# A change to a kernel

A Trainium2 kernel in Tile. Each change is traced through the code before it is run; then its result is given, and at the end why.

## The inputs

From the reference program:

~~~python
D_MODEL = 1024
BATCH = 1
SEQ = 256
DEPTH = 2
N_A_LAYERS = DEPTH // 2
N_B_LAYERS = DEPTH - N_A_LAYERS
A_CHUNK = 128
A_GROUPS = 8
A_WIDTH = 2 * D_MODEL
A_GROUP_DIM = A_WIDTH // A_GROUPS
B_HEADS = 16
B_HEAD_DIM = D_MODEL // B_HEADS
B_BLOCK = 256
B_TOPK = 3
B_QCHUNK = 32
N_EXPERTS = 64
TOP_K = 8
N_GROUPS = 8
TOPK_GROUPS = 4
EXPERT_DIM = 256
SHARED_DIM = 256
ROUTED_SCALE = 2.5
MOE_ROW_BLOCK = 128
RMS_EPS = 1e-6
LN_EPS = 1e-5
NEG_INF = -1e30
DEPTH_2 = 4
N_MIXERS = 3
BLOCK = 128
ROPE_THETA = 10000.0
NORM_EPS = 1e-6
A_HEADS = 8
A_HEAD_DIM = D_MODEL // (2 * A_HEADS)
A_V_DIM = 2 * A_HEAD_DIM
A_IN = 4 * A_HEADS * A_HEAD_DIM + A_HEADS * A_V_DIM
B_HEAD_DIM_2 = D_MODEL // B_HEADS
B_IN = 3 * B_HEADS * B_HEAD_DIM_2
C_HEADS = 16
C_KV_HEADS = 2
C_GROUP = C_HEADS // C_KV_HEADS
C_HEAD_DIM = 64
WINDOW = 128
C_IN = (C_HEADS + 2 * C_KV_HEADS) * C_HEAD_DIM
ROPE_DIM = 64
FFN_HIDDEN = -(-8 * D_MODEL // (3 * 256)) * 256
N_A = (DEPTH_2 + 2) // 3
def setup_inputs(seed=0):
    out = dict(first_inputs(seed))
    for name, value in second_inputs(seed + 1).items():
        if name != "x":
            out[name + "_2"] = value
    return out
def setup_inputs(seed=0):
    import zlib
    import numpy as np
    out = dict(_drawn_inputs(seed))
    spreads = {}
    factors = {'norm_mix': 6.261,
     'a_b_in': 4.754,
     'a_ln_g': 8.0,
     'a_ln_b': 8.0,
     'a_b_s': 5.034,
     'kv_norm': 8.0,
     'kv_ada_b': 2.694,
     'c_sinks_2': 4.524,
     'norm_ffn': 5.451,
     'moe_bias': 4.111}
    for name, (base, spread) in spreads.items():
        noise = np.random.default_rng([zlib.crc32(name.encode()), seed]).standard_normal(out[name].shape)
        drawn = base * np.exp(spread * noise) if base else spread * noise
        out[name] = __import__('jax').numpy.asarray(drawn.astype(out[name].dtype))
    for name, factor in factors.items():
        out[name] = (out[name] * factor).astype(out[name].dtype)
    return out
~~~

## The kernel

This version passes the check below. Parts that the changes do not touch are left out, as marked.

~~~python
# ... lines 1 to 5 stand in the diff
from numpy import float32 as np_f32
F32 = mybir.dt.float32
F32R = mybir.dt.float32r
BF16 = mybir.dt.bfloat16
I32 = mybir.dt.int32
AF = mybir.ActivationFunctionType
OP = mybir.AluOpType
AX = mybir.AxisListType
D = 1024
S = 256
NE = 64
RMS_EPS = 1e-6
# ... lines 18 to 27 stand in the diff
DENSE = 2
CLASSES = [(128, 10), (64, 20), (32, 32)]
CAPS = [S] * DENSE + [c for c, n in CLASSES for _ in range(n)]
def place_order():
# ... lines 32 to 37 left out
    return [x for _, _, x in sorted(out)]
class Net:
    def __init__(self, ctx, tc, ins, out, taps=None, upto=None):
        self.tc, self.nc, self.i, self.out = tc, tc.nc, ins, out
        self.upto = upto
# ... lines 43 to 49 stand in the diff
    def phase(self, tags, banks, small=False):
        self.stack.close()
        self.ps = self.stack.enter_context(self.tc.tile_pool(name="ps", bufs=1, space=bass.MemoryType.PSUM,
                                                             reuse_waits="tile"))
        self.banks = banks
        self.pp = self.stack.enter_context(self.tc.tile_pool(name="pp", bufs=1, reuse_waits="tile"))
        self.rp = self.stack.enter_context(self.tc.tile_pool(name="rp", bufs=1, reuse_waits="tile")) if small else None
        self.tags = tags
        self.nload = 0
    def T(self, tag, shape, dt=F32):
        return self.pp.tile([128] + list(shape), dt, name=tag, tag=tag, bufs=self.tags[tag])
    def ts(self, n, p=128, dt=F32):
        return self.sm.tile([p, n], dt, name="sm", tag="sm", padded_shape=[128, 8])
    def col(self):
        return self.colp.tile([128, 8], F32, name="col", tag="col")
    def pw(self, tag, shape=(512,)):
        return self.ps.tile([128] + list(shape), F32, name=tag, tag=tag, bufs=self.banks[tag])
    def consts(self):
        nc, c = self.nc, self.cst
        it = self.T("a1", [128], I32)
        nc.gpsimd.iota(it, pattern=[[1, 128]], base=0, channel_multiplier=-1)
        self.ident = c.tile([128, 128], F32, name="ident")
        nc.vector.tensor_scalar(self.ident, it, 0.0, None, op0=OP.is_equal)
        self.gt = c.tile([128, 128], F32, name="gt")
        nc.vector.tensor_scalar(self.gt, it, 0.0, None, op0=OP.is_gt)
        self.le = c.tile([128, 128], F32, name="le")
        nc.vector.tensor_scalar(self.le, it, 0.0, None, op0=OP.is_le)
# ... lines 77 to 83 left out
        nc.gpsimd.iota(self.io, pattern=[[1, S]], base=0, channel_multiplier=0,
# ... lines 85 to 88 left out
        self.mhalf = c.tile([128, 2], F32, name="mhalf")
# ... lines 90 to 98 stand in the diff
        for j, src in enumerate(srcs):
            self.nc.sync.dma_start(t if len(srcs) == 1 else t[:, j], src)
        return t
    def parts(self, f, h, l):
        self.nc.scalar.copy(h, f)
        self.nc.vector.tensor_sub(l, f, h.bitcast(F32))
# ... lines 105 to 111 stand in the diff
        self.nc.gpsimd.dma_start(t, src.rearrange("(p k) -> p k", k=8))
        return t
    def bc(self, src, n):
        return bass.AP(tensor=src.tensor, offset=src.offset, ap=[[0, 128], [1, n]])
    def row(self, tag, src, n):
        t = self.T(tag, [n])
        self.nc.gpsimd.dma_start(t, self.bc(src, n))
        return t
    def rstd(self, srcs, n, eps):
        nc = self.nc
        ss = self.ts(len(srcs))
        for j, s in enumerate(srcs):
            junk = self.T("j", [s.shape[1]], BF16)
            nc.scalar.activation(junk, s, AF.Square, scale=1.0 / math.sqrt(n), accum_out=ss[:, j:j + 1])
        r, a = self.ts(1), self.ts(1)
        if len(srcs) == 2:
            nc.vector.tensor_scalar(a, ss[:, 0:1], ss[:, 1:2], eps, op0=OP.add, op1=OP.add)
        else:
            nc.vector.tensor_scalar(a, ss, eps, None, op0=OP.add)
        nc.gpsimd.tensor_tensor(r, a, self.mhalf[:, 0:1], op=OP.pow)
        return r
    def norm_row(self, x):
        r = self.rstd([x], D, RMS_EPS)
        xn = self.T("kx", [D])
        self.nc.vector.tensor_scalar(xn, x, r, None, op0=OP.mult)
        return xn
# ... lines 138 to 150 left out
    def to_T(self, xn, *mods):
        h = [(self.T("h4", [8, 128], F32R), self.T("h4", [8, 128], F32R)) for _ in mods]
        for n, ks, f in self.rows_to(xn, mods, lambda n, ks: self.T("n2", [4, 128])):
            self.parts(f, h[n][0][:, ks], h[n][1][:, ks])
        return h
    def to_full(self, xn, g, sh):
        hf = self.T("a8", [8, S])
# ... lines 158 to 166 left out
    def units_of(self, w, c0, n):
        wv = w.rearrange("(p k) n -> p k n", k=8)
        kn = 2048 // n
        return [self.load(wv[:, kn * j:kn * j + kn, c0:c0 + n], [kn, n]) for j in range(8 // kn)]
    def proj_rows(self, h, units, n, tag="A"):
        ws = [self.split(u) for u in units]
        kn = 8 // len(units)
        ps = [self.pw(tag), self.pw(tag)]
        for t in range(2):
            for k in range(8):
                hw, lw = ws[k // kn]
                if len(hw.shape) == 4:
                    wk = hw[:, :, k % kn, :], lw[:, :, k % kn, :]
                    o = ps[t][:, 0:n].rearrange("p (a b) -> p a b", a=2)
                else:
                    wk = hw[:, k % kn, :], lw[:, k % kn, :]
                    o = ps[t][:, 0:n]
                self.mm3(o, (h[t][0][:, k], h[t][1][:, k]), wk, k == 0, k == 7)
# ... lines 185 to 203 stand in the diff
        nc = self.nc
# ... lines 205 to 207 left out
        nc.scalar.activation(sc, cc, AF.Silu)
        self.crep = self.cst.tile([128, 8, 32], F32, name="crep")
        nc.vector.tensor_copy(self.crep, sc[:, :, None].to_broadcast([128, 8, 32]))
    def ada_steps(self, w, b, n, kind, res):
        nc = self.nc
        st = {}
        def unit(half, j):
# ... lines 215 to 222 left out
            c0 = n * D + half * 512
# ... lines 224 to 227 left out
                nc.tensor.matmul(st["ps"][32 * g:32 * g + 32], self.crep[:, 4 * j + g], t[:, g],
                                 start=j == 0, stop=j == 1)
# ... lines 230 to 232 left out
            nc.vector.tensor_copy(row, st["ps"])
# ... lines 234 to 252 left out
        self.wT = self.T("wT", [8, 128])
# ... lines 254 to 273 left out
        st = self.sm.tile([128, 2, 4, 6], F32, name="bst", tag="bst", bufs=1)
# ... lines 275 to 324 left out
        it = [(tuple((yh[:, m], yl[:, m]) for m in range(2)), self.out_unit(i["a_w_out"][0], u))
              for u, (yh, yl) in enumerate(y)]
        accs = self.accs()
# ... lines 328 to 333 left out
        for half in range(2):
# ... lines 335 to 338 left out
    def swiglu_full(self, hf, wg, wu, wd, out):
        nc = self.nc
        a = self.T("n2", [2, S])
        for m in range(2):
            ps = self.pw("G", (2, S))
            ms = slice(128 * m, 128 * m + 128)
            for q, w in enumerate((wg, wu)):
                for k in range(8):
                    nc.tensor.matmul(ps[:, q], w[:, k, ms], hf[:, k], start=k == 0, stop=k == 7)
            nc.scalar.activation(a[:, m], ps[:, 0], AF.Silu)
            nc.vector.tensor_mul(a[:, m], a[:, m], ps[:, 1])
        for t in range(2):
            for half in range(2):
                cs = slice(512 * half, 512 * half + 512)
                ps = self.pw("Y")
                for m in range(2):
                    nc.tensor.matmul(ps, a[:, m, 128 * t:128 * t + 128], wd[:, m, cs], start=m == 0, stop=m == 1)
                out(t, cs, ps)
# ... lines 357 to 359 left out
        rt = {}
# ... lines 361 to 364 left out
        ps = self.pw("X", (8, NE))
# ... lines 366 to 424 left out
        nc.vector.tensor_reduce(s2, wt, axis=AX.X, op=OP.add)
# ... lines 426 to 429 left out
        wk = rp.tile([128, 2, NE], F32, name="wk", tag="wk")
        pt = self.pw("X", (4, 128))
# ... lines 432 to 436 left out
        pr = self.pw("X", (8, NE))
# ... lines 438 to 442 left out
        pp = self.pw("X", (8, NE))
# ... lines 444 to 457 left out
        wo = rp.tile([128, 2, NE], F32, name="wo", tag="wo")
# ... lines 459 to 485 left out
    def expert_w(self, li, e):
        i = self.i
        def one(w, kk):
            src = w[li, bass.ds(e, 1)]
            return src.rearrange("o (p k) n -> p (o k) n", k=8) if kk == 8 else \
                src.rearrange("o (m p) n -> p (o m) n", p=128)
        return (lambda: self.load(one(i["moe_w_gate"], 8), [8, 256]),
                lambda: self.load(one(i["moe_w_up"], 8), [8, 256]),
# ... lines 494 to 502 stand in the diff
        n = len(groups) * 128
        P = self.T("n2", [2, S], F32R)
        for b, (r0, cap) in enumerate(groups):
            m = 128 // cap
# ... lines 507 to 511 left out
        xg = self.T("xg", [8, S])
        for k in range(0, 8, 2):
            ps = self.pw("X", (2, S))
            for kk in range(2):
                for t in range(2):
                    for q, x in enumerate((xh, xl)):
                        nc.tensor.matmul(ps[:, kk, 0:n], x[:, t, bass.ds(k + kk, 128, step=8)], P[:, t, 0:n],
                                         start=t == 0 and q == 0, stop=t == 1 and q == 1)
# ... lines 520 to 526 stand in the diff
        w = [self.expert_w(li, self.rank_id(r0 + j)) for j in range(m)]
# ... lines 528 to 534 left out
        tw = self.ts(4)
# ... lines 536 to 540 left out
        pt = self.T("a1", [S], F32R)
# ... lines 542 to 549 left out
        a = self.T("a1", [256])
        nc.scalar.activation(a, gu[:, 0], AF.Silu)
        nc.vector.tensor_mul(a, a, gu[:, 1])
        pT = self.pw("C", (4, 128))
        for f in range(2):
# ... lines 555 to 561 stand in the diff
            for f in range(2):
# ... lines 563 to 571 stand in the diff
                ps = self.pw("Y")
# ... lines 573 to 579 stand in the diff
        nc.vector.memset(self.low8, 1.0)
        nc.gpsimd.affine_select(self.low8, self.low8, pattern=[[1, 8], [-1, 8]], compare_op=OP.is_gt, fill=0.0,
# ... lines 582 to 584 left out
        while j < NE:
            n = j
            while n < NE and CAPS[n] == CAPS[j]:
# ... lines 588 to 590 left out
        p = self.pw("X", (8, NE))
# ... lines 592 to 611 stand in the diff
        nl = len(late)
        done = 0
        for n, x in enumerate(order):
# ... lines 615 to 637 stand in the diff
            e = nc.sync.value_load(rt["oid"][0:1, 0, bass.ds(j, 1)], min_val=0, max_val=NE - 1)
            r = nc.vector.value_load(rt["oid"][0:1, 1, bass.ds(j, 1)], min_val=0, max_val=NE - 1)
# ... lines 640 to 646 stand in the diff
        nc.vector.tensor_copy(self.ib, self.ident)
        self.mc = c.tile([128, 128], BF16, name="mc")
        nc.vector.memset(self.mc, 0.0)
        nc.gpsimd.affine_select(self.mc, self.mc, pattern=[[-1, 128]], compare_op=OP.is_ge, fill=NEG,
                                base=0, channel_multiplier=1)
        self.mw = c.tile([128, 128], BF16, name="mw")
        nc.vector.memset(self.mw, 0.0)
        nc.gpsimd.affine_select(self.mw, self.mw, pattern=[[1, 128]], compare_op=OP.is_gt, fill=NEG,
                                base=0, channel_multiplier=-1)
        z = c.tile([128, 3, 128], F32, name="mstk")
        nc.vector.memset(z, -1.0)
        for b in (0, 2):
# ... lines 659 to 664 stand in the diff
        nc.gpsimd.dma_start(pi, self.i["positions_2"][0].rearrange("(t p) -> p t", p=128))
        pf = c.tile([128, 2], F32, name="posf")
        nc.vector.tensor_copy(pf, pi)
        inv = self.T("a1", [32])
# ... lines 669 to 676 left out
        for off, add in ((0.25, math.pi / 2), (0.0, 0.0)):
# ... lines 678 to 690 left out
        self.rope = c.tile([128, 2, 2, 2, 64], F32, name="rope")
# ... lines 692 to 707 left out
        ps = self.pw("C", (4, 128))
# ... lines 709 to 711 left out
    def rows(self, ps, t, rope, s):
# ... lines 713 to 715 left out
        else:
            self.nc.scalar.activation(r, ps[t], AF.Copy, scale=1.0 if s else 0.125)
        return self.rows_T(r, 4)
    def k_T(self, ps, rope):
        k = self.T("kx", [4, S])
# ... lines 721 to 743 stand in the diff
            nc.tensor.matmul(ps[:, 0], self.ib, self.mc, start=False, stop=False, skip_group_check=True)
# ... lines 745 to 747 left out
            pss.append(ps)
# ... lines 749 to 753 left out
        n2 = nm.rearrange("p (a b) -> p a b", b=2)
# ... lines 755 to 759 left out
        for a in range(2):
            nc.scalar.activation(sm[:, a, 0], pss[a][:, 0], AF.Exp, bias=nm[:, 2 * a:2 * a + 1],
                                 accum_out=su[:, 2 * a:2 * a + 1])
# ... lines 763 to 773 left out
        ps = self.pw("C", (4, 128))
# ... lines 775 to 788 left out
    def softmax_pair(self, c, kT, vs, win, out, sink=None):
        nc = self.nc
        sm = self.T("sm", [2, 3, 128])
        su = self.softmax(c, kT, win, sm, sink)
        rs = self.ts(4)
        nc.vector.reciprocal(rs, su)
        for a in range(2):
            nc.vector.tensor_scalar(sm[:, a, 0], sm[:, a, 0], rs[:, 2 * a:2 * a + 1], None, op0=OP.mult)
# ... lines 797 to 809 stand in the diff
            nc.tensor.matmul(ps[:, 2], kT[:, 128:256], q[:, 128:256], start=False, stop=False, skip_group_check=True)
            z = ps[:, 0:3]
            le = self.T("sm", [2, 3, 128])
            l, e = le[:, 0], le[:, 1]
            nc.vector.tensor_scalar(l, z, 0.0, None, op0=OP.max)
            nc.vector.scalar_tensor_tensor(e, l, -2.0, z, op0=OP.mult, op1=OP.add)
            nc.scalar.activation(e, e, AF.Exp)
            nc.scalar.activation(e, e, AF.Ln, bias=1.0)
            nc.vector.tensor_add(l, l, e)
            nc.vector.tensor_mul(l, l, self.mstk)
            st.append((ps, fl, z, l))
        yield
        for ps, fl, z, l in st:
# ... lines 823 to 826 left out
            p = self.T("pt", [3, 128])
            nc.scalar.activation(p, z, AF.Exp)
            for b in (0, 2):
# ... lines 830 to 836 stand in the diff
        sm = self.T("sm", [2, 3, 128])
        su = self.softmax(c, kT, False, sm)
        rs, f = self.ts(4), self.ts(2)
        nc.vector.reciprocal(rs, su)
        nc.vector.scalar_tensor_tensor(f, rs[:, 2:4], lam, su[:, 0:2], op0=OP.mult, op1=OP.mult)
        nc.vector.scalar_tensor_tensor(sm[:, 0, 0], sm[:, 1, 0], f[:, 0:1], sm[:, 0, 0], op0=OP.mult, op1=OP.add)
# ... lines 843 to 849 stand in the diff
        nc.tensor.matmul(o[:, 1], p[:, 2], v[:, 1], start=False, stop=True)
        ss, a, r = self.ts(2), self.ts(2), self.ts(2)
        on = self.T("a1", [2, 128])
        for t in range(2):
            nc.scalar.activation(on[:, t], o[:, t], AF.Square, scale=rs[:, t:t + 1], accum_out=ss[:, t:t + 1])
        nc.vector.tensor_scalar(a, ss, 1.0 / 128.0, RMS_EPS, op0=OP.mult, op1=OP.add)
        nc.gpsimd.tensor_tensor(r, a, self.mhalf, op=OP.pow)
        nc.vector.tensor_mul(r, r, rs[:, 0:2])
        for t in range(2):
            nc.vector.tensor_scalar(on[:, t], o[:, t], r[:, t:t + 1], None, op0=OP.mult)
        yield
# ... lines 861 to 895 stand in the diff
        return o[n // 2][0][:, n % 2], o[n // 2][1][:, n % 2]
# ... lines 897 to 903 stand in the diff
        return lambda a, t: v[:, t, 64 * a:64 * a + 64]
    def moba(self, hk, hq, fill):
        i = self.i
        return self.attend(i["b_w_q"][0], 0, hq, i["kv_w_k"], 0, hk, i["kv_w_v"], 0, hk, i["b_w_o"][0], False,
                           lambda c, k, v, o: self.softmax_pair(c, k, self.of_pair(v), False, o), fill)
    def stick(self, h):
# ... lines 910 to 939 stand in the diff
        for t in range(2):
            nc.scalar.copy(v[:, t], ps[t][:, 128:256])
            r, d = self.T("a1", [128]), self.T("a1", [2, 2, 64])
            self.do_rope(ps[t][:, 0:128], 2, 1, t, r)
            nc.vector.tensor_copy(d, r.rearrange("p (h d) -> p h d", d=64)[:, :, None].to_broadcast([128, 2, 2, 64]))
# ... lines 945 to 956 stand in the diff
        nu = i["ffn_w_gate_2"].shape[2] // 256
        wg = i["ffn_w_gate_2"][li].rearrange("(p k) n -> p k n", k=8)
        wu = i["ffn_w_up_2"][li].rearrange("(p k) n -> p k n", k=8)
        accs, pend = None, []
        for u in range(nu):
            cs = slice(256 * u, 256 * u + 256)
            un = [self.load([wg[:, 4 * j:4 * j + 4, cs], wu[:, 4 * j:4 * j + 4, cs]], [2, 4, 256]) for j in range(2)]
            ps = self.proj_rows(h, un, 512, "B" if u else "A")
            ah, al = self.T("ob", [2, S], F32R), self.T("ob", [2, S], F32R)
            pt = self.pw("C", (2, 2, 128))
            for t in range(2):
                s = self.T("a1", [256])
                nc.scalar.activation(s, ps[t][:, 0:256], AF.Silu)
                nc.vector.tensor_mul(s, s, ps[t][:, 256:512])
                for m in range(2):
                    nc.tensor.transpose(pt[:, t, m], s[:, 128 * m:128 * m + 128], self.ident)
                tk = slice(128 * t, 128 * t + 128)
# ... lines 974 to 983 stand in the diff
        r = self.rstd(accs[t], D, RMS_EPS)
        for half in range(2):
            cs = slice(512 * half, 512 * half + 512)
# ... lines 987 to 1010 stand in the diff
            if li < 3:
                g = self.colload(ng[li + 1, 0])
# ... lines 1013 to 1021 stand in the diff
        for t in range(2):
            self.nc.sync.dma_start(self.out[0, 128 * t:128 * t + 128], self.x[t])
    def start(self):
        self.x = [self.cst.tile([128, D], F32, name=f"x{t}") for t in range(2)]
        for t in range(2):
            self.nc.sync.dma_start(self.x[t], self.i["x"][0, 128 * t:128 * t + 128])
    def run(self):
# ... lines 1029 to 1034 left out
        R = [[{} for _ in range(6)] for _ in range(2)]
        K = [{}, {}]
        def steps(li, *ns):
            return [f for n in ns for f in self.ada_steps(i["ada_w"][li], i["ada_b"][li], n, kinds[n], R[li][n])]
        xn = [self.norm_row(x) for x in self.x]
# ... lines 1040 to 1044 left out
        def fill():
            for f in todo[0:2]:
                f()
            del todo[0:2]
# ... lines 1049 to 1053 left out
        accs = self.gmlp(h, fill)
        rest()
        xn = []
        for t in range(2):
            self.add_gated(accs, R[0][2]["v"], t)
        if self.upto == "gmlp":
            return self.store()
        self.phase(MOE_TAGS, BANKSX, small=True)
        self.moe_consts()
# ... lines 1063 to 1073 stand in the diff
        gq = self.gain(self.colload(i["norm_mix"][1]), R[1][1]["v"])
        h = [self.to_T(self.norm_row(x), (gk, K[0]["v"]), (gq, R[1][0]["v"])) for x in self.x]
        accs = self.moba([a[0] for a in h], [a[1] for a in h], fill)
# ... lines 1077 to 1081 left out
        self.phase(MOE_TAGS, BANKSX, small=True)
        xn = [self.norm_row(x) for x in self.x]
        g = self.gain(self.colload(i["norm_ffn"][1]), R[1][4]["v"])
# ... lines 1085 to 1098 stand in the diff
        n = Net(ctx, tc, ins, out, taps, upto)
# ... lines 1100 to 1106 left out
def kernel(**inputs):
# ... lines 1108 to 1111 left out
    arrays, ins = {}, {}
    for name in _INS:
        a = np.ascontiguousarray(inputs[name])
        arrays[f"in_{name}_dram"] = a
        ins[name] = nc.dram_tensor(f"in_{name}_dram", a.shape, mybir.dt.from_np(a.dtype), kind="ExternalInput").ap()
# ... lines 1117 to 1121 left out
~~~

## The check

Each version is built for the chip and then run in the instruction-level simulator with its race detector on. The run must end, and the outputs must be finite and agree with the reference within bounds. A version can fail by a data race, a semaphore race, a deadlock, NaN or inf, wrong values, a read of memory that it has not written, or a refusal by the build. The simulator fills memory that was never written with NaN and refuses most reads of bytes that still belong to an earlier tile. Tile gives a tile its slot at its first write; tiles of one tag take their slots in the order in which the code first writes them, while other ready work may be reordered; a deadlock over slots is found when the kernel is built. The race detector takes semaphore waits and drains, with what follows from them, as order. Queue order serves between TensorE's matmuls and transposes, except in the row-tile case below; on another engine it does not order a compute instruction's write after an earlier compute instruction's read, whatever the distance. It also counts as data races, when nothing orders them, two engines on one PSUM bank and 32-partition quadrant, reads included; two matmuls from different row tiles of one tiling mode into one bank and quadrant; and two Pool instructions in which different Q7 cores both read or both write the same 16 partitions, the cores being counted from each operand's start partition. A wait on an engine's compute instruction covers its earlier compute instructions. Most reads of SBUF or PSUM bytes last written under another tensor's name are refused, padding included.

## Change 1, to the kernel above

~~~diff
--- before.py
+++ after.py
@@ -1,5 +1,5 @@
 import math
-from contextlib import ExitStack
+from contextlib import ExitStack, nullcontext
 import concourse.bass as bass
 import concourse.tile as tile
 from concourse import mybir
@@ -18,10 +18,13 @@
 LN_EPS = 1e-5
 NEG = -1e30
 RINGN = 3
-GMLP_TAGS = dict(z8=2, wT=1, uu=2, h4=4, ob=16, kx=5, gr=1, n2=5, j=1, a1=2, ar=1, hw=3, lw=3)
-MOBA_TAGS = dict(h4=8, ob=8, qz=1, kx=3, v=2, gr=1, n2=4, ro=2, sm=2, pt=4, j=1, a1=4, ar=1, hw=3, lw=3)
-TAGS2 = dict(h4=4, ob=8, qz=1, kx=4, v=2, gr=1, n2=4, ro=2, sm=2, pt=4, j=1, a1=4, hw=4, lw=4)
-MOE_TAGS = dict(a8=1, xg=2, x8=2, y8=1, kx=2, gr=1, y4=4, n2=4, a1=6, r2=5, ar=1, j=1)
+ORDER = [('k', 0, 0), ('q', 0, 0), ('v', 0, 1), ('k', 1, 2), ('q', 1, 2), ('v', 1, 2)]
+WSTEPS = 2
+R2 = 7
+GMLP_TAGS = dict(z8=2, wT=1, uu=2, h4=4, ob=16, kx=4, gr=1, n2=5, j=1, a1=2, ar=1, hw=3, lw=3)
+MOBA_TAGS = dict(qz=2, h4=8, ob=8, kx=3, v=2, gr=1, n2=4, ro=2, sm=2, pt=4, j=1, a1=4, ar=1, hw=3, lw=3)
+TAGS2 = dict(qz=2, h4=4, ob=8, kx=3, v=2, gr=1, n2=4, ro=2, sm=2, pt=3, j=1, a1=4, hw=4, lw=4)
+MOE_TAGS = dict(a8=1, xg=2, x8=2, kx=4, gr=1, n2=4, a1=6, r2=R2, vv=3, ar=1, j=1)
 BANKS1 = dict(A=3, B=2, C=2, E=1)
 BANKS2 = dict(A=4, B=2, C=2)
 BANKSX = dict(G=2, X=2, C=1, Y=2, E=1)
@@ -43,7 +46,7 @@
         e = ctx.enter_context
         self.cst = e(tc.tile_pool(name="cst", bufs=1))
         self.ring = e(tc.tile_pool(name="ring", bufs=RINGN))
-        self.sm = e(tc.tile_pool(name="sm", bufs=24))
+        self.sm = e(tc.tile_pool(name="sm", bufs=34))
         self.colp = e(tc.tile_pool(name="colp", bufs=14))
         self.stack = ExitStack()
         ctx.callback(self.stack.close)
@@ -90,9 +93,10 @@
         nc.vector.memset(self.mhalf, -0.5)
     def load(self, srcs, shape):
         srcs = srcs if isinstance(srcs, list) else [srcs]
-        n = RINGN + self.tags.get("r2", 0)
+        r = self.tags.get("r2", 0)
+        n = RINGN + r
         self.nload += 1
-        if "r2" in self.tags and self.nload % n % 2 == 0:
+        if (self.nload * r) // n > (self.nload - 1) * r // n:
             t = self.T("r2", shape)
         else:
             t = self.ring.tile([128] + list(shape), F32, name="w", tag="w")
@@ -105,7 +109,9 @@
     def split(self, w):
         h = self.T("hw", list(w.shape[1:]), F32R)
         l = self.T("lw", list(w.shape[1:]), F32R)
-        self.parts(w, h, l)
+        n = w.shape[1] // min(2, w.shape[1])
+        for a in range(0, w.shape[1], n):
+            self.parts(w[:, a:a + n], h[:, a:a + n], l[:, a:a + n])
         return h, l
     def colload(self, src):
         t = self.col()
@@ -185,19 +191,21 @@
         return ps
     def out_unit(self, w, u):
         return self.load(w.rearrange("(m p) n -> p m n", p=128)[:, 2 * u:2 * u + 2], [2, D])
-    def acc_units(self, accs, items, first, last):
+    def acc_units(self, accs, items, first, last, hold=None):
         nc = self.nc
         items = [(a, self.split(u)) for a, u in items]
+        ins = None
         for t in range(2):
             tk = slice(t * 128, t * 128 + 128)
             for n, (a, w) in enumerate(items):
-                for m in range(2):
-                    st = first and n == 0 and m == 0
-                    sp = last and n == len(items) - 1 and m == 1
-                    for (x, y, s0, s1) in ((0, 0, st, False), (0, 1, False, False), (1, 0, False, sp)):
-                        for half in range(2):
-                            nc.tensor.matmul(accs[t][half], a[m][x][:, tk],
-                                             w[y][:, m, half * 512:half * 512 + 512], start=s0, stop=s1)
+                with self.tc.issue_after(ins) if t and n == hold else nullcontext():
+                    for m in range(2):
+                        st = first and n == 0 and m == 0
+                        sp = last and n == len(items) - 1 and m == 1
+                        for (x, y, s0, s1) in ((0, 0, st, False), (0, 1, False, False), (1, 0, False, sp)):
+                            for half in range(2):
+                                ins = nc.tensor.matmul(accs[t][half], a[m][x][:, tk],
+                                                       w[y][:, m, half * 512:half * 512 + 512], start=s0, stop=s1).ins
     def accs(self):
         return [[self.pw("A"), self.pw("A")], [self.pw("A"), self.pw("E" if "E" in self.banks else "A")]]
     def ada_init(self):
@@ -494,9 +502,15 @@
                 lambda: self.load(one(i["moe_w_down"], 2), [2, 1024]))
     def rank_id(self, r):
         return self.nc.sync.value_load(self.rt["ids"][0:1, r:r + 1], min_val=0, max_val=NE - 1)
-    def add_weighted(self, y, wcol):
+    def add_weighted(self, gate, wcol=None):
+        nc = self.nc
         def out(t, cs, ps):
-            self.nc.vector.scalar_tensor_tensor(y[:, t, cs], ps, wcol(t), y[:, t, cs], op0=OP.mult, op1=OP.add)
+            v = self.T("vv", [512])
+            if wcol:
+                nc.vector.scalar_tensor_tensor(v, ps, wcol(t), gate["v"][:, cs], op0=OP.mult, op1=OP.mult)
+            else:
+                nc.vector.tensor_mul(v, ps, gate["v"][:, cs])
+            nc.vector.tensor_add(self.x[t][:, cs], self.x[t][:, cs], v)
         return out
     def gather(self, groups, xh, xl, gm, sh):
         nc, rt = self.nc, self.rt
@@ -520,7 +534,7 @@
                 nc.scalar.activation(xg[:, k + kk, 0:n], ps[:, kk, 0:n], AF.Identity,
                                      scale=gm[:, k + kk:k + kk + 1], bias=sh[:, k + kk:k + kk + 1])
         return P, xg
-    def group(self, li, b, r0, cap, P, xg, y):
+    def group(self, li, b, r0, cap, P, xg, gate):
         nc, rt = self.nc, self.rt
         m = 128 // cap
         s0 = 128 * b
@@ -555,7 +569,7 @@
             nc.tensor.transpose(pT[:, f], a[:, 128 * f:128 * f + 128], self.ident)
         aT = self.T("a1", [2, 128])
         nc.vector.tensor_copy(aT, pT[:, 0:2])
-        yh, yl = self.T("y4", [1024], F32R), self.T("y4", [1024], F32R)
+        yh, yl = self.T("kx", [1024], F32R), self.T("kx", [1024], F32R)
         for half in range(2):
             cs = slice(512 * half, 512 * half + 512)
             py = self.pw("Y")
@@ -563,9 +577,9 @@
                 for j in range(m):
                     js = slice(j * cap, j * cap + cap)
                     nc.tensor.matmul(py[js], aT[:, f, js], wd[j][:, f, cs], start=f == 0, stop=f == 1)
-            nc.scalar.activation(yh[:, cs], py, AF.Copy, scale=tw[:, 3:4])
-            nc.vector.scalar_tensor_tensor(yl[:, cs], py, tw[:, 3:4], yh[:, cs].bitcast(F32),
-                                           op0=OP.mult, op1=OP.subtract)
+            v = self.T("vv", [512])
+            nc.vector.scalar_tensor_tensor(v, py, tw[:, 3:4], gate["v"][:, cs], op0=OP.mult, op1=OP.mult)
+            self.parts(v, yh[:, cs], yl[:, cs])
         for t in range(2):
             for half in range(2):
                 cs = slice(512 * half, 512 * half + 512)
@@ -573,7 +587,7 @@
                 tk = slice(t * 128, t * 128 + 128)
                 nc.tensor.matmul(ps, pt[:, tk], yh[:, cs], start=True, stop=False)
                 nc.tensor.matmul(ps, pt[:, tk], yl[:, cs], start=False, stop=True)
-                nc.vector.tensor_add(y[:, t, cs], y[:, t, cs], ps)
+                nc.vector.tensor_add(self.x[t][:, cs], self.x[t][:, cs], ps)
     def moe_consts(self):
         nc, c = self.nc, self.cst
         self.low8 = c.tile([128, 8, 8], F32, name="low8")
@@ -592,20 +606,22 @@
         nc.tensor.matmul(p[0:NE, 0, 0:1], self.caps[0:1, 0:NE], self.ones[0:1, 0:1], start=True, stop=True)
         self.capc = c.tile([NE, 1], F32, name="capc")
         nc.vector.tensor_copy(self.capc, p[0:NE, 0, 0:1])
-    def moe(self, li, xn, g, sh, gate, early=(), late=()):
+    def moe(self, li, xn, g, sh, gate, gates, early=(), late=(), aside=lambda: None):
         nc, i = self.nc, self.i
         hf = self.to_full(xn, g, sh)
         self.rt = rt = self.route(hf, li)
         xh, xl = self.T("x8", [2, D], F32R), self.T("x8", [2, D], F32R)
         for t in range(2):
             self.parts(xn[t], xh[:, t], xl[:, t])
-        y = self.T("y8", [2, D])
-        for f in early:
+        for f in gates:
             f()
         self.swiglu_full(hf, self.load(i["sh_w_gate"][li].rearrange("(p k) n -> p k n", k=8), [8, 256]),
                          self.load(i["sh_w_up"][li].rearrange("(p k) n -> p k n", k=8), [8, 256]),
                          self.load(i["sh_w_down"][li].rearrange("(m p) n -> p m n", p=128), [2, D]),
-                         lambda t, cs, ps: nc.scalar.copy(y[:, t, cs], ps))
+                         self.add_weighted(gate))
+        for f in early:
+            f()
+        aside()
         order = place_order()
         part = [x[1:] for x in order if x[0] == "part"]
         late = list(late)
@@ -615,23 +631,16 @@
             if x[0] == "full":
                 r = x[1]
                 w = [f() for f in self.expert_w(li, self.rank_id(r))]
-                self.swiglu_full(hf, *w, self.add_weighted(y, lambda t, r=r: rt["w"][:, t, r:r + 1]))
+                self.swiglu_full(hf, *w, self.add_weighted(gate, lambda t, r=r: rt["w"][:, t, r:r + 1]))
             else:
                 if done % 2 == 0:
                     P, xg = self.gather(part[done:done + 2], xh, xl, g, sh)
-                self.group(li, done % 2, x[1], x[2], P, xg, y)
+                self.group(li, done % 2, x[1], x[2], P, xg, gate)
                 done += 1
             while late and (nl - len(late)) * len(order) < (n + 1) * nl:
                 late.pop(0)()
-            if n == len(order) // 2:
-                self.overflow(li, hf, y)
-        for t in range(2):
-            for half in range(2):
-                cs = slice(512 * half, 512 * half + 512)
-                z = self.T("n2", [512])
-                nc.vector.tensor_mul(z, y[:, t, cs], gate["v"][:, cs])
-                nc.vector.tensor_add(self.x[t][:, cs], self.x[t][:, cs], z)
-    def overflow(self, li, hf, y):
+        self.overflow(li, hf, gate)
+    def overflow(self, li, hf, gate):
         nc, tc, rt = self.nc, self.tc, self.rt
         n = nc.values_load(rt["nov"][0:1, 0:1], min_val=0, max_val=NE)
         with tc.For_i(0, n, 1) as j:
@@ -640,7 +649,7 @@
             wc = self.ts(2)
             nc.vector.tensor_copy(wc, rt["wo"][:, :, bass.ds(r, 1)].rearrange("p t o -> p (t o)"))
             w = [f() for f in self.expert_w(li, e)]
-            self.swiglu_full(hf, *w, self.add_weighted(y, lambda t: wc[:, t:t + 1]))
+            self.swiglu_full(hf, *w, self.add_weighted(gate, lambda t: wc[:, t:t + 1]))
     def attn_consts(self):
         nc, c = self.nc, self.cst
         self.ib = c.tile([128, 128], BF16, name="ib")
@@ -659,6 +668,36 @@
             nc.gpsimd.affine_select(z[:, b], z[:, b], pattern=[[1, 128]], compare_op=OP.is_gt, fill=0.0,
                                     base=0, channel_multiplier=-1)
         self.mstk = z
+    def attn_tiles(self):
+        self.qz = [self.T("qz", [2, 4, S]) for _ in range(2)]
+        for a in range(2):
+            for qz in self.qz:
+                for b in range(2):
+                    self.nc.gpsimd.memset(qz[64 * a:64 * a + 64, 1 - a, 2 * b:2 * b + 2], 0.0)
+    def second_consts(self):
+        nc, i, c = self.nc, self.i, self.cst
+        self.attn_consts()
+        self.rope_tables()
+        self.lam, self.sg = [], []
+        for inst, layer in ((0, 0), (1, 3)):
+            li = 0.8 - 0.6 * math.exp(-0.3 * layer)
+            lp = self.row("a1", i["a_lambda_2"][inst], 256)
+            s = self.ts(2)
+            l4 = lp.rearrange("p (a b d) -> p a b d", a=2, b=2)
+            pr = self.T("a1", [2, 64])
+            nc.vector.tensor_tensor(pr, l4[:, :, 0], l4[:, :, 1], op=OP.mult)
+            nc.vector.tensor_reduce(s, pr, axis=AX.X, op=OP.add)
+            nc.scalar.activation(s, s, AF.Exp)
+            lam = c.tile([128, 1], F32, name=f"lam{inst}")
+            nc.vector.tensor_sub(lam, s[:, 1:2], s[:, 0:1])
+            nc.vector.tensor_scalar(lam, lam, -li, None, op0=OP.add)
+            sg = c.tile([128, 1], F32, name=f"sg{inst}")
+            nc.gpsimd.dma_start(sg, i["a_subln_2"][inst].rearrange("(p o) -> p o", o=1))
+            nc.vector.tensor_scalar(sg, sg, 1.0 - li, None, op0=OP.mult)
+            self.lam.append(lam)
+            self.sg.append(sg)
+        self.sk = c.tile([128, 16], F32, name="sinks")
+        nc.gpsimd.dma_start(self.sk, self.bc(i["c_sinks_2"][0], 16))
     def rope_tables(self):
         nc, c = self.nc, self.cst
         pi = c.tile([128, 2], I32, name="posi")
@@ -721,23 +760,20 @@
         for t in range(2):
             self.nc.scalar.copy(k[:, :, 128 * t:128 * t + 128], self.rows(ps, t, rope, 1))
         return k
-    def q_T(self, ps, rope):
+    def q_T(self, ps, rope, g):
         nc = self.nc
         for t in range(2):
             p = self.rows(ps, t, rope, 0)
             for a in range(2):
                 hs = slice(64 * a, 64 * a + 64)
                 eng = nc.scalar.copy if a else nc.vector.tensor_copy
-                eng(self.qz[hs, a, :, 128 * t:128 * t + 128], p[hs])
-    def attn_tiles(self):
-        self.qz = self.T("qz", [2, 4, S])
-        self.nc.gpsimd.memset(self.qz, 0.0)
+                eng(self.qz[g][hs, a, :, 128 * t:128 * t + 128], p[hs])
     def softmax(self, c, kT, win, sm, sink=None):
         nc = self.nc
         pss = []
         for a in range(2):
             ps = self.pw("B", (4, 128))
-            q = self.qz[:, a, c]
+            q = self.qz[c // 4][:, a, c % 4]
             nc.tensor.matmul(ps[:, 0], q[:, 0:128], kT[:, 0:128], start=True, stop=False, skip_group_check=True)
             nc.tensor.matmul(ps[:, 1:3].rearrange("p b k -> p (b k)"), q[:, 128:256], kT, start=False, stop=False,
                              skip_group_check=True)
@@ -797,13 +833,13 @@
             nc.vector.tensor_scalar(sm[:, a, 1:3], sm[:, a, 1:3], rs[:, 2 * a + 1:2 * a + 2], None, op0=OP.mult)
         yield
         pts = [self.pT(sm[:, a]) for a in range(2)]
-        yield
+        yield c // 4
         self.parts(self.pv_pair(pts, vs), *out)
     def stick_pair(self, c, kT, vs, out):
         nc = self.nc
         st, pts = [], []
         for a in range(2):
-            q = self.qz[:, a, c]
+            q = self.qz[c // 4][:, a, c % 4]
             ps = self.pw("B", (4, 128))
             fl = ps[:, 0:2].rearrange("p b q -> p (b q)")
             nc.tensor.matmul(fl, kT[:, 0:128], q, start=True, stop=False, skip_group_check=True)
@@ -830,7 +866,7 @@
                 nc.gpsimd.affine_select(p[:, b], p[:, b], pattern=[[1, 128]], compare_op=OP.is_gt, fill=0.0,
                                         base=0, channel_multiplier=-1)
             pts.append(p)
-        yield
+        yield c // 4
         self.parts(self.pv_pair(pts, vs), *out)
     def diff_head(self, c, kT, v, lam, sg, out):
         nc = self.nc
@@ -843,7 +879,7 @@
         nc.vector.scalar_tensor_tensor(sm[:, 0, 1:3], sm[:, 1, 1:3], f[:, 1:2], sm[:, 0, 1:3], op0=OP.mult, op1=OP.add)
         yield
         p = self.pT(sm[:, 0])
-        yield
+        yield c // 4
         o = self.pw("C", (4, 128))
         nc.tensor.matmul(o[:, 0], p[:, 0], v[:, 0], start=True, stop=True)
         nc.tensor.matmul(o[:, 1], p[:, 1], v[:, 0], start=True, stop=False)
@@ -861,35 +897,45 @@
         q = self.rows_T(on.rearrange("p t e -> p (t e)"), 2).rearrange("p t e -> p (t e)")
         nc.scalar.activation(out[0], q, AF.Copy, scale=sg)
         nc.vector.scalar_tensor_tensor(out[1], q, sg, out[0].bitcast(F32), op0=OP.mult, op1=OP.subtract)
-    def stages(self, cores, n):
+    def stages(self, n, ready=2):
         for _ in range(n):
             if self.coming:
-                self.under.append(self.coming.pop(0)())
-            for g in list(self.under):
-                if next(g, self) is self:
-                    self.under.remove(g)
+                self.under.append([self.coming.pop(0)(), None])
+            for e in list(self.under):
+                if e[1] is not None and e[1] >= ready:
+                    continue
+                with self.tc.high_priority(offset=500):
+                    e[1] = next(e[0], self)
+                if e[1] is self:
+                    self.under.remove(e)
     def attend(self, wq, q0, hq, wk, k0, hk, wv, v0, hv, wo, rope, core, fill=lambda: None):
         nc = self.nc
         o = [(self.T("ob", [2, S], F32R), self.T("ob", [2, S], F32R)) for _ in range(4)]
         self.under, self.coming = [], []
-        step = lambda n: self.stages(None, n)
-        for g in range(2):
-            kT = self.k_T(self.proj_rows(hk, self.units_of(wk, k0 + 512 * g, 512), 512), rope)
-            if g:
-                step(2)
+        ready = 0
+        kT = [None, None]
+        v = [self.T("v", [2, 512]) for _ in range(2)]
+        for what, g, steps in ORDER:
+            c0 = 512 * g
+            if what == "k":
+                ps = self.proj_rows(hk, self.units_of(wk, k0 + c0, 512), 512)
+                self.stages(steps, ready)
+                kT[g] = self.k_T(ps, rope)
+            elif what == "q":
+                ps = self.proj_rows(hq, self.units_of(wq, q0 + c0, 512), 512)
+                self.stages(steps, ready)
+                self.q_T(ps, rope, g)
+                self.coming += [lambda c=c, g=g, n=4 * g + c: core(
+                    n, kT[g][:, c], v[g][:, :, 128 * c:128 * c + 128], self.of_chunk(o, n)) for c in range(4)]
+            else:
+                ps = self.proj_rows(hv, self.units_of(wv, v0 + c0, 512), 512)
+                self.stages(steps, ready)
+                for t in range(2):
+                    nc.scalar.copy(v[g][:, t], ps[t])
+                ready = g + 1
             fill()
-            self.q_T(self.proj_rows(hq, self.units_of(wq, q0 + 512 * g, 512), 512), rope)
-            v = self.T("v", [2, 512])
-            self.coming += [lambda c=c, kT=kT, v=v, n=4 * g + c: core(
-                c, kT[:, c], v[:, :, 128 * c:128 * c + 128], self.of_chunk(o, n)) for c in range(4)]
-            step(1 if g == 0 else 2)
-            fill()
-            ps = self.proj_rows(hv, self.units_of(wv, v0 + 512 * g, 512), 512)
-            for t in range(2):
-                nc.scalar.copy(v[:, t], ps[t])
-            step(1)
-            fill()
-        step(9)
+        while self.under or self.coming:
+            self.stages(1)
         return self.attn_out(o, wo)
     @staticmethod
     def of_chunk(o, n):
@@ -897,7 +943,7 @@
     def attn_out(self, o, wo):
         accs = self.accs()
         it = [(tuple(self.of_chunk(o, 2 * u + m) for m in range(2)), self.out_unit(wo, u)) for u in range(4)]
-        self.acc_units(accs, it, True, True)
+        self.acc_units(accs, it, True, True, 0)
         return accs
     @staticmethod
     def of_pair(v):
@@ -910,30 +956,14 @@
         w = self.i["b_w_in_2"][0]
         return self.attend(w, 0, h, w, 1024, h, w, 2048, h, self.i["b_w_out_2"][0], False,
                            lambda c, k, v, o: self.stick_pair(c, k, self.of_pair(v), o))
-    def diff(self, h, inst, layer):
-        nc, i = self.nc, self.i
+    def diff(self, h, inst):
+        i = self.i
         w = i["a_w_in_2"][inst]
-        li = 0.8 - 0.6 * math.exp(-0.3 * layer)
-        lp = self.row("a1", i["a_lambda_2"][inst], 256)
-        s = self.ts(2)
-        l4 = lp.rearrange("p (a b d) -> p a b d", a=2, b=2)
-        pr = self.T("a1", [2, 64])
-        nc.vector.tensor_tensor(pr, l4[:, :, 0], l4[:, :, 1], op=OP.mult)
-        nc.vector.tensor_reduce(s, pr, axis=AX.X, op=OP.add)
-        nc.scalar.activation(s, s, AF.Exp)
-        lam = self.cst.tile([128, 1], F32, name=f"lam{inst}")
-        nc.vector.tensor_sub(lam, s[:, 0:1], s[:, 1:2])
-        nc.vector.tensor_scalar(lam, lam, li, -1.0, op0=OP.add, op1=OP.mult)
-        sg = self.cst.tile([128, 1], F32, name=f"sg{inst}")
-        nc.gpsimd.dma_start(sg, i["a_subln_2"][inst].rearrange("(p o) -> p o", o=1))
-        nc.vector.tensor_scalar(sg, sg, 1.0 - li, None, op0=OP.mult)
         return self.attend(w, 0, h, w, 1024, h, w, 2048, h, i["a_w_out_2"][inst], True,
-                           lambda c, k, v, o: self.diff_head(c, k, v, lam, sg, o))
+                           lambda c, k, v, o: self.diff_head(c, k, v, self.lam[inst], self.sg[inst], o))
     def window(self, h):
         nc, i = self.nc, self.i
         w = i["c_w_in_2"][0]
-        sk = self.cst.tile([128, 16], F32, name="sinks")
-        nc.gpsimd.dma_start(sk, self.bc(i["c_sinks_2"][0], 16))
         o = [(self.T("ob", [2, S], F32R), self.T("ob", [2, S], F32R)) for _ in range(4)]
         ps = self.proj_rows(h, self.units_of(w, 1024, 256), 256)
         v, kT = self.T("v", [2, 128]), self.T("kx", [2, S])
@@ -945,12 +975,14 @@
             nc.scalar.copy(kT[:, :, 128 * t:128 * t + 128], self.rows_T(d.rearrange("p h e d -> p (h e d)"), 2))
         self.under, self.coming = [], []
         for g in range(2):
-            self.q_T(self.proj_rows(h, self.units_of(w, 512 * g, 512), 512), True)
-            self.coming += [lambda c=c, g=g, n=4 * g + c: self.softmax_pair(
-                c, kT[:, g], lambda a, t: v[:, t, 64 * g:64 * g + 64], True, self.of_chunk(o, n), sk[:, 2 * n:2 * n + 2])
+            self.q_T(self.proj_rows(h, self.units_of(w, 512 * g, 512), 512), True, g)
+            self.coming += [lambda g=g, n=4 * g + c: self.softmax_pair(
+                n, kT[:, g], lambda a, t: v[:, t, 64 * g:64 * g + 64], True, self.of_chunk(o, n),
+                self.sk[:, 2 * n:2 * n + 2])
                 for c in range(4)]
-            self.stages(None, 4)
-        self.stages(None, 4)
+            self.stages(WSTEPS if g == 0 else 4)
+        while self.under or self.coming:
+            self.stages(1)
         return self.attn_out(o, i["c_w_out_2"][0])
     def ffn(self, h, li):
         nc, i = self.nc, self.i
@@ -974,10 +1006,10 @@
                 self.parts(pt[:, t], ah[:, :, tk], al[:, :, tk])
             if u == 1:
                 accs = self.accs()
-            if pend and u < nu - 1:
+            if pend and u < nu - 2:
                 self.acc_units(accs, [pend.pop(0)], u == 1, False)
             pend.append((tuple((ah[:, m], al[:, m]) for m in range(2)), self.out_unit(i["ffn_w_down_2"][li], u)))
-        self.acc_units(accs, pend, False, True)
+        self.acc_units(accs, pend, False, True, 0)
         return accs
     def add_normed(self, accs, g, t):
         nc = self.nc
@@ -987,24 +1019,23 @@
             y = self.T("n2", [512])
             nc.vector.scalar_tensor_tensor(y, accs[t][half], r, g[:, cs], op0=OP.mult, op1=OP.mult)
             nc.vector.tensor_add(self.x[t][:, cs], self.x[t][:, cs], y)
-    def second(self):
+    def second(self, h):
         ng = self.i["norm_gains_2"]
-        g = self.colload(ng[0, 0])
-        h = [self.to_T(self.norm_row(x), (g, None))[0] for x in self.x]
         for li in range(4):
             kind, inst = li % 3, li // 3
             gr = self.row("gr", ng[li, 1], D)
             g = self.colload(ng[li, 2])
             if kind == 0:
-                accs = self.diff(h, inst, li)
+                accs = self.diff(h, inst)
             elif kind == 1:
                 accs = self.stick(h)
             else:
                 accs = self.window(h)
             h = []
             for t in range(2):
-                self.add_normed(accs, gr, t)
-                h += self.to_T(self.norm_row(self.x[t]), (g, None))
+                with self.tc.high_priority(offset=500):
+                    self.add_normed(accs, gr, t)
+                    h += self.to_T(self.norm_row(self.x[t]), (g, None))
             if self.upto == f"sa{li}":
                 return
             gr = self.row("gr", ng[li, 3], D)
@@ -1013,9 +1044,10 @@
             accs = self.ffn(h, li)
             h = []
             for t in range(2):
-                self.add_normed(accs, gr, t)
-                if li < 3:
-                    h += self.to_T(self.norm_row(self.x[t]), (g, None))
+                with self.tc.high_priority(offset=500):
+                    self.add_normed(accs, gr, t)
+                    if li < 3:
+                        h += self.to_T(self.norm_row(self.x[t]), (g, None))
             if self.upto == f"sf{li}":
                 return
     def store(self):
@@ -1063,11 +1095,10 @@
         xn = [self.norm_row(x) for x in self.x]
         g = self.gain(self.colload(i["norm_ffn"][0]), R[0][4]["v"])
         kv = [f for n in (1, 0) for f in self.ada_steps(i["kv_ada_w"], i["kv_ada_b"], n, "col", K[n])]
-        self.moe(0, xn, g, R[0][3]["v"], R[0][5], steps(1, 1, 0) + kv, steps(0, 5))
+        self.moe(0, xn, g, R[0][3]["v"], R[0][5], steps(0, 5), steps(1, 1, 0) + kv, (), self.second_consts)
         if self.upto == "moe0":
             return self.store()
         self.phase(MOBA_TAGS, BANKS1)
-        self.attn_consts()
         self.attn_tiles()
         todo += steps(1, 2, 4, 3)
         gk = self.gain(self.colload(i["kv_norm"]), K[1]["v"])
@@ -1085,14 +1116,27 @@
         self.moe(1, xn, g, R[1][3]["v"], R[1][5], steps(1, 5))
         self.phase(TAGS2, BANKS2)
         self.attn_tiles()
+        g = self.colload(i["norm_gains_2"][0, 0])
         gf = self.row("gr", i["final_norm"], D)
-        for t in range(2):
-            xn = self.norm_row(self.x[t])
-            nc.vector.tensor_mul(self.x[t], xn, gf)
+        h = []
+        for t in range(2):
+            q = self.T("kx", [D])
+            nc.vector.tensor_mul(q, self.x[t], gf)
+            r = self.rstd([self.x[t]], D, RMS_EPS)
+            ss, a, r2 = self.ts(1), self.ts(1), self.ts(1)
+            junk = self.T("j", [D], BF16)
+            nc.scalar.activation(junk, q, AF.Square, scale=1.0 / math.sqrt(D), accum_out=ss)
+            nc.vector.tensor_mul(a, r, r)
+            nc.vector.tensor_scalar(a, a, ss, RMS_EPS, op0=OP.mult, op1=OP.add)
+            nc.gpsimd.tensor_tensor(r2, a, self.mhalf[:, 0:1], op=OP.pow)
+            nc.vector.tensor_mul(r2, r2, r)
+            xn = self.T("kx", [D])
+            nc.vector.tensor_scalar(xn, q, r2, None, op0=OP.mult)
+            h += self.to_T(xn, (g, None))
+            nc.scalar.activation(self.x[t], q, AF.Copy, scale=r)
         if self.upto == "fin":
             return self.store()
-        self.rope_tables()
-        self.second()
+        self.second(h)
         self.store()
 def build(tc, ins, out, taps=None, upto=None):
     with ExitStack() as ctx:
~~~

### Trace

1. The diff in order.
   - Imports: `nullcontext`.
   - Tag tables: `qz` 1→2 in both attention phases; MOE loses `y8` and `y4`, `kx` 2→4, `r2` 5→7, new `vv=3`; GMLP `kx` 5→4; TAGS2 `kx` 4→3, `pt` 4→3. Pool `sm` 24→34.
   - `load`: new ring/r2 split. `split`: two halves.
   - `acc_units`: `hold` with `issue_after`.
   - MoE: `add_weighted`, `group` and `overflow` add into `self.x` after multiplying by the gate; `y` is gone; overflow moves to the end.
   - `attn_tiles`: two `qz` tiles, eight partial Pool memsets. `second_consts`: lambda, sublayer gain, sinks, rope, run in the MOE phase.
   - `q_T` indexes `qz[g]`, `softmax` and `stick_pair` index `qz[c // 4]`; `stages` and `attend` are reordered with `ready`.
   - `window`, `ffn`, `second`, and a final norm fused with the first layer norm.

2. `load`. With r=7, n=10, nload 1..10 gives floor(0.7·nload) = 0,1,2,2,3,4,4,5,6,7, so loads 2, 3, 5, 6, 8, 9 and 10 take `r2` and 1, 4, 7 take the ring: 7 and 3, matching the slots. With r=0 the test is 0 > 0 and the ring is used. A tag serves its slots in load order, so the split itself makes no cycle.

3. `split`. For shape [4,512], n = 4 // 2 = 2, a = 0, 2. For [2,4,256], n = 1, a = 0, 1. For [2,1024], n = 1. Every element of h and l is written.

4. Does `gate["v"]` exist before the shared expert reads it? `for f in gates: f()` precedes the shared `swiglu_full`, and the calls give `steps(0, 5)` and `steps(1, 5)`. Yes. The sum x + gate·(shared + Σ w·expert) equals the removed x + gate·y. In `group`, `v` is py·tw·gate, split into yh and yl and scattered by `pt`; the gate varies only along the columns, so multiplying before the scatter is right. `vv` holds 512 floats, one PSUM bank wide. `kx` holds [1024] tiles; xn is read by `to_full` and `parts` before the first group rotates the four slots. Overflow afterwards only adds to x. Closed.

5. Lambda. Before: (s0 − s1 + li)·(−1). After: (s1 − s0) + (−li). Equal. `lam[inst]` uses layers 0 and 3, as the old `li` did. The sinks are DMAed before `window` reads them.

6. Final norm. q = x·gf; the new x is q·r. Its mean square is r²·mean(q²), so r2 = r·(r²·ss + eps)^(−1/2), and xn = q·r2. `a` is r², then a·ss + eps, as required. `self.x[t]` is overwritten after `rstd` and `q` have read it, an order that the tile history carries. Closed.

7. `attend`. Order: k0, q0, v0 with one step, k1 with two, q1 with two, v1 with two. At v0's step ready = 0: a fresh generator has e[1] None and runs its first part. Its matmuls read kT[0] and qz[0], both written. A generator that yields c//4 = 0 stops while ready is 0, and ready becomes 1 only after v[0] is copied. Chunks 4..7 yield 1 and stop until ready is 2. `self.stages(1)` in the final loop uses ready=2, so every one ends with `next(e[0], self)` returning self. `pv_pair` never reads an unwritten v. The `of_chunk(o, n)` indices with n = 0..7 fit four pairs.

8. `hold`. At t=1, n=0, `ins` is the last matmul of t=0: an edge forward in program order on TensorE, so no cycle. `ffn` now holds back two units; `ob` has 8 slots, each unit takes two, and the third unit's `pend` is popped after its tiles are written, so at most three units are live.

9. Space. MOE drops 24 KiB and gains 8 + 16 + 6 = 30. MOBA gains 8 from `qz`; its printed tags come to about 166 KiB, plus 24 of ring and the constants. The unprinted constants and the `ar` shape keep the total from being formed; it is close to the limit.

10. `attn_tiles`. The memset is `self.nc.gpsimd.memset(qz[64 * a:64 * a + 64, 1 - a, 2 * b:2 * b + 2], 0.0)`. Are all bytes covered? Partitions 0–63 of half 1 and 64–127 of half 0 are zeroed, and `q_T` writes `[hs, a]`, the other two quarters. Every byte read by the score matmuls is written, for all four chunks.

11. The same memsets under the Pool rule. The removed line was one memset from partition 0, so core k wrote 16k..16k+15. With a=1 the operand starts at 64: counted from the start partition, cores 0–3 write partitions 64–127. Among the eight, a=0 uses cores 0–3 on 0–63 and a=1 uses cores 0–3 on 64–127: no shared partitions with different cores.

12. The next Pool compute instruction? In TAGS2, after `self.attn_tiles()`, `self.rstd([self.x[t]], D, RMS_EPS)` ends in `nc.gpsimd.tensor_tensor(r, a, self.mhalf[:, 0:1], op=OP.pow)`, on 128 partitions: cores 4–7 write 64–127. The last four memsets wrote those partitions from cores 0–3. In MOBA, `norm_row` after `attn_tiles` does the same.

13. Does anything order them? The pow depends on `a`, written by VectorE from an ACT sum over x; none of these reads `qz`. `r` is a slot of `sm`, whose old users belong to the earlier phase. `colload` and `row` put DMAs on the Pool queue, which are no wait on the memset. The first reader of `qz` is a score matmul, far later. The Trainium skill's GPSIMD page says consecutive Pool instructions are no barrier between Q7 cores: each core begins the next instruction when its own share ends. So queue order does not close it, and the check counts two different cores writing the same 16 partitions as a data race, even though the bytes differ. Only an unseen wait added by the builder would close it; no printed line is one.

14. Weighing. Arithmetic, slots and generator order close. The MOBA space total stays open, without a line that breaks it. The pair of an a=1 memset and the following pow has no printed ordering and is met in the MOBA phase first. The forecast is a data race between Pool instructions, with real doubt over whether the builder separates them.

Verdict before the run: it fails with a data race (chance of passing: 43 in 100).

### Result

The version deadlocked.

~~~text
DeadlockException: Deadlock detected!
Tile hw_7785 (needed by I-7787, InstTensorCopy from kernel.py::107) is waiting for a slot of tag 'hw' (without tag= or offset=, a tile's tag is its name) of pool 'pp' (bufs=3); all of that tag's slots are held by hw_7767, hw_7773, hw_7779.
If the tiles on a line above must be live at the same time, raise bufs= for their tag or give some of them another tag.
  line 1162, in kernel: with tile.TileContext(nc) as tc:
~~~

## Trying a fix

The message names the copy in `parts`, writing `hw_7785`, with three `hw` tiles held. The numbers step by six: one `split` makes `h`, `l`, two copies and two subtractions. So four consecutive splits meet three slots. That fits `attn_out` under `MOBA_TAGS`: four `out_unit` items, `hw=3`. Item 0's tile is freed after its t=1 matmuls. The new `hold` of 0 puts those behind `ins`, the last t=0 matmul, which reads item 3, and item 3 waits for item 0's slot: a cycle. Without the edge the t=1 matmuls may run early. A repair can drop the edge where the slots are fewer than the items. More `hw` and `lw` slots would cost 16 KiB in a tight phase. `TAGS2` has four slots, and `ffn` ends with three items, so both keep it.

~~~diff
--- before.py
+++ after.py
@@ -944,5 +944,5 @@
         accs = self.accs()
         it = [(tuple(self.of_chunk(o, 2 * u + m) for m in range(2)), self.out_unit(wo, u)) for u in range(4)]
-        self.acc_units(accs, it, True, True, 0)
+        self.acc_units(accs, it, True, True, 0 if len(it) <= self.tags["hw"] else None)
         return accs
     @staticmethod
~~~

In the MOBA phase the matmuls again have only accumulation order, so item 0's t=1 matmuls can free its slots for item 3, as in the passing version. The `TAGS2` calls keep the hold with enough slots. No space is added. Faults hidden behind the deadlock remain possible: the pair of a partition-64 memset and the following pow on Pool, or the ring of three while `ffn` holds back two units. The first carries most of the doubt. Chance of passing: 71 in 100.

The patched version passed the check.

The run confirms that the conditional hold lets the build finish and the check pass; the patched version was not run on a chip. The patch cures the fault: in the MOBA phase the matmuls that release item 0's slots no longer wait for the matmul that needs item 3's tile. Dropping the edge was not the only repair: a fourth `hw` and `lw` slot would also break the cycle, where the space allows it. It gives up the hold in the MOBA phase, where t=1 matmuls may again go before the last ones of t=0. The printed `hold` calls under `TAGS2` need no mending.

## Why change 1 failed

The deciding rule is the slot rule: a tile's slot comes free only after its last reader, so an order edge may not put that reader behind a write that needs the slot. Items 1 and 2 could not free one instead: their t=1 matmuls add into the `accs[1]` tiles that item 0's first t=1 matmuls start. Before the change `acc_units` had no `issue_after`, so item 0's t=1 matmuls could be scheduled before item 3's t=0 ones.

On a chip. The build stops while the instructions are being ordered, so no program exists and nothing reaches a chip.

The trace in hindsight. Step 8 failed: "an edge forward in program order on TensorE, so no cycle." It followed only the order edge and never asked who holds the `hw` slots. It counted `ob` for `ffn` but not `hw` for `attn_out`. Step 14 repeated the error when it said that slots close. Four items in `range(4)`, `hw=3` in `MOBA_TAGS`, and a hold on the first item's second use were all printed. For `ffn`, step 8 spoke of two units held back and a pop at the third; with 11 units nothing is popped at u = 9 and 10, and three are left in `pend` at the end, which fit `hw=4`.

Steps 12 to 14 forecast a Pool race between the `qz` memsets and the `pow`, and the verdict built on them missed the result. The deadlock came before any race could be looked for. The patched version leaves those memsets and the `pow` as they were and passed, so the check found no race there. Step 13 itself left open a wait added by the builder; what orders the pair, if anything, is not printed. The space total that step 9 left open did not stop the patched version either.

To carry over. When a change adds an order edge between instructions, count the tiles of each tag that must be written before the edge's source can run. If they are more than `bufs`, enough of the earlier tiles must have all their users free to run before the source, neither behind the edge nor behind an instruction that is.
